# A change to a kernel

A Trainium2 kernel in raw Bass. Each change is traced through the code before it is run; then its result is given, and at the end why.

## The inputs

From the reference program:

~~~python
D_MODEL = 2048
BATCH = 1
SEQ = 256
DEPTH = 2
N_A = DEPTH // 2
N_B = DEPTH - N_A
A_QK_DIM = 128
A_V_DIM = 2 * A_QK_DIM
A_HEADS = D_MODEL // A_V_DIM
A_WIDTH = A_HEADS * A_V_DIM
B_HEAD_DIM = 128
B_HEADS = D_MODEL // B_HEAD_DIM
B_WIDTH = B_HEADS * B_HEAD_DIM
BLOCK = 128
NEG = -1e30
EPS = 1e-5
DN_ALPHA = (2.0 * DEPTH) ** 0.25
DN_BETA = (8.0 * DEPTH) ** -0.25
DEPTH_2 = 1
GRID_W = 64
CTX_LEN = 256
N_MIXERS = 2
S5_GROUP = 16
S5_GROUPS = D_MODEL // S5_GROUP
S5_STATE = 64
S5_DT_MIN = 0.001
S5_DT_MAX = 0.1
HG_HEADS = 16
HG_DK = D_MODEL // HG_HEADS
HG_DV = D_MODEL // HG_HEADS
HG_CHUNK = 32
MLP_HIDDEN = 4 * D_MODEL
NORM_EPS = 1e-6
_drawn_inputs = setup_inputs
def setup_inputs(seed=0):
    out = dict(first_inputs(seed))
    for name, value in second_inputs(seed + 1).items():
        if name != "x":
            out[name + "_2"] = value
    return out
def setup_inputs(seed=0):
    import zlib
    import numpy as np
    out = dict(_drawn_inputs(seed))
    spreads = {}
    factors = {'b_mod': 5.731,
     'a_lam_q1': 7.892,
     'a_lam_k1': 8.0,
     'a_lam_q2': 8.0,
     'a_lam_k2': 6.597,
     'a_subln_g': 25.873,
     'kv_b_mod': 8.0,
     'ctx_2': 83.456,
     'c_ctx_2': 158.848,
     'norm_mix_pre_2': 3.799,
     'norm_mix_post_2': 4.011,
     'norm_mlp_pre_2': 3.584,
     'norm_mlp_post_2': 4.133,
     's5_a_re_2': 200.0,
     's5_a_im_2': 3.732,
     's5_log_dt_2': 4.764,
     's5_b_re_2': 4.348,
     's5_b_im_2': 4.294,
     's5_c_re_2': 4.315,
     's5_c_im_2': 4.269}
    for name, (base, spread) in spreads.items():
        noise = np.random.default_rng([zlib.crc32(name.encode()), seed]).standard_normal(out[name].shape)
        drawn = base * np.exp(spread * noise) if base else spread * noise
        out[name] = __import__('jax').numpy.asarray(drawn.astype(out[name].dtype))
    for name, factor in factors.items():
        out[name] = (out[name] * factor).astype(out[name].dtype)
    return out
~~~

## The kernel

This version passes the check below. Parts that the changes do not touch are left out, as marked.

~~~python
import math
from contextlib import ExitStack
import concourse.bass as bass
from concourse import mybir
F32 = mybir.dt.float32
F32R = mybir.dt.float32r
ALU = mybir.AluOpType
ACT = mybir.ActivationFunctionType
AX = mybir.AxisListType.X
MUL, ADD, SUB, MAX, MIN = ALU.mult, ALU.add, ALU.subtract, ALU.max, ALU.min
D = 2048
KT = 16
# ... lines 13 to 19 left out
GA, GD, GC, GM, GV = (0, 1, 2), (0, 1, 2, 3), (5, 6), (4,), (0, 1, 2, 3, 5, 6)
GL, GT, GO = (0, 1), (2, 3), (2, 3, 5, 6)
class Turns:
    def __init__(self):
        self.at, self.turn, self.had = {}, {}, {}
    def use(self, key, group, dmas=1):
        k = self.turn.get(group, 0)
        self.turn[group] = k + 1
        place = group[k % len(group)]
        self.had[place] = self.had.get(place, 0) + dmas
        self.at[key] = (place, self.had[place])
class Order:
    def __init__(self, sems):
        self.sems, self.n, self.own = sems, {}, None
    def up(self, name):
        self.n[name] = self.n.get(name, 0) + 1
        self.own = (self.sems[name], self.n[name])
        return self.sems[name], 1
# ... lines 38 to 56 left out
N_PRE, NT, NG = 12, 5, 4
# ... lines 58 to 61 left out
FRONT = [(kind, 0, p) for kind in ("wout0", "q", "g", "k", "v", "wout1") for p in range(4)]
GLU = [(kind, 0, p) for p in range(4) for kind in ("value", "gate")]
MLP = [(kind, g, p) for g in range(4) for kind in ("in", "out") for p in range(4)]
STEPS = FRONT + GLU + MLP
N_Q, N_K, N_W1, N_GLU, N_MLP, NS = 4, 12, 20, len(FRONT), len(FRONT) + len(GLU), len(STEPS)
# ... lines 67 to 82 left out
OPERAND = {"pre": 0, N_Q: 1, N_K: 2, N_GLU: 3, N_MLP: 4}
# ... lines 84 to 88 left out
def tables():
    ring, bank = Turns(), Turns()
# ... lines 91 to 117 left out
    for i in range(3):
        bank.use(("cols", i), GA)
    for j in range(8):
        mod(j)
        if j == 4:
            bank.use(("lam",), GA)
# ... lines 124 to 153 left out
    for t in range(21):
        if 0 <= t - 5 < 16:
            bank.use(("ao", t - 5), GC)
        if 0 <= t - 4 < 16:
            bank.use(("at", t - 4), GT)
# ... lines 159 to 164 left out
    for layer in range(2):
        for k in range(8) if layer == 0 else (7,):
            bank.use(("oT", layer, k), (GO, GA)[layer])
        for n in (range(0, N_W1), range(N_W1, N_GLU))[layer]:
            if n in (N_Q, N_K):
                for k in range(8):
                    bank.use(("xt", STEPS[n][0], k), GA)
            if n == N_K:
                bank.use(("zf",), GC)
            step(n)
# ... lines 175 to 184 stand in the diff
            if 0 <= t - 2 < 32:
                bank.use(("ft", t - 2), GT)
            if t < 32:
                bank.use(("fs", t), GL)
            if t in MOD_AT_B:
                mod(MOD_AT_B[t])
            if t in GATE_AT:
                bank.use(("bc", "m1g", GATE_AT[t]), GC)
            if t in TURN_AT_B:
                bank.use(("oT", 1, TURN_AT_B[t]), GT)
# ... lines 195 to 208 left out
    for n in range(N_GLU, NS):
# ... lines 210 to 213 left out
        if n == N_MLP - 1:
            for k in range(8):
                bank.use(("xt", "mlp", k), GA)
    return ring, bank
def build(nc, A, out):
    ctx = ExitStack()
    with ctx:
        ring_t, bank_t = tables()
        names = ["rows", "x", "ctx", "hc", "kk", "lam", "sub", "b", "c", "ar", "ai", "dt", "ms0", "ms1", "cl0", "cl1", "toep", "out", "bcg", "bcb",
                 "zf", "x_out", "x_back", "te0", "te1", "te2", "te3", "st0", "st1", "st2", "p0", "p1", "p2", "p3", "x1",
# ... lines 224 to 230 stand in the diff
        LANDED = [ctx.enter_context(nc.semaphore(f"ring{i}_landed")) for i in range(NSLOT)]
        FILLED = [ctx.enter_context(nc.semaphore(f"bank{i}_filled")) for i in range(7)]
        EMPTIED = [ctx.enter_context(nc.semaphore(f"bank{i}_emptied")) for i in range(7)]
        def landed(*key):
            i, n = ring_t.at[key]
            return LANDED[i], 16 * n
        def filled(*key):
            i, n = bank_t.at[key]
            return FILLED[i], n
        def emptied(*key):
            i, n = bank_t.at[key]
            return EMPTIED[i], n
        def fill(*key):
            return FILLED[bank_t.at[key][0]], 1
        def bank(*key):
            return banks[bank_t.at[key][0]]
        sb = lambda name, n: ctx.enter_context(nc.sbuf_tensor(name, [128, n], F32))
        sbr = lambda name, n: ctx.enter_context(nc.sbuf_tensor(name, [128, n], F32R))
        plain = ExitStack()
# ... lines 250 to 256 stand in the diff
        MODC = sb("MODC", 416)
        st = sb("st", 256)
        cpad = sb("cpad", 512)
        ROWS = sb("mod_rows", 512)
        first = ctx.enter_context(ExitStack())
        sb1 = lambda name, n: first.enter_context(nc.sbuf_tensor(name, [128, n], F32))
        AR = sb1("arena", 28672)
        LT = sb1("LT", 2 * 128 * 17)
        L1, L2 = LT[:, 0:2304], LT[:, 2304:4352]
        MSB = sb1("MSB", 2048)
# ... lines 267 to 271 left out
        first.close()
        second = ExitStack()
        second.enter_context(nc.sbuf_tensor("x_turn", [128, 4096], F32))
        AH, AL, AW = (second.enter_context(nc.sbuf_tensor(n_, [128, 4096], F32R)) for n_ in ("att_hi", "att_lo", "att_w_hi"))
        second.close()
        sb("x_stays", 4096)
        y_mlp = sb("y_mlp", 4096)
        N1 = sb("n1", 4096)
        HH, HL, DH, DL = (sbr(n_, 4096) for n_ in ("in_hi", "in_lo", "hid_hi", "hid_lo"))
        WHI = sbr("w_hi", 4096)
        banks = [ctx.enter_context(nc.psum_tensor(f"bank{i}", [128, 512], F32)) for i in range(8)]
# ... lines 283 to 295 left out
        def slot(*key):
            i = ring_t.at[key][0]
# ... lines 298 to 300 left out
        def chunk_lo(*key):
            i = ring_t.at[key][0]
# ... lines 303 to 338 left out
        ctmp = sm[:, 15 * 128 + 48:15 * 128 + 96]
# ... lines 340 to 344 left out
        def mod_acc(j):
            i = DVE_NO[j] % 2
            return MSB[:, 512 * i:512 * i + 512] if j > 47 else (L2[:, 0:512], L1[:, 1536:2048])[i]
        def mod_base(j):
            return MOD_OFF[MOD_OF[MODS[j][0]]] + MODS[j][1]
        def mod_c(j):
            group = MODS[j][0]
            return slice(1, 3) if group == "m2a" else slice(1, 2) if MOD_OF[group] == "m2" else slice(0, 1)
# ... lines 353 to 356 left out
        smt = [sm[:, i * 128:(i + 1) * 128] for i in range(15)]
# ... lines 358 to 361 left out
        L2v = L2[:, :].rearrange("p (r d t) -> p r d t", r=2, t=8)
# ... lines 363 to 374 left out
        GXB = [sm[:, 0:512], reg(R3 + 2560, 512)]
        def stage(pnl):
            i, before = pnl % 3, pnl // 3
            return sm[:, 512 + 512 * i:1024 + 512 * i], f"st{i}", before
        def proj_dst(pnl):
            which, loc = pnl // 8, pnl % 8
            if which < 2:
                return proj_d[which][:, 512 * loc:512 * loc + 512]
            return proj_d[which].rearrange("p (t n) -> p t n", t=2)[:, loc % 2, 512 * (loc // 2):512 * (loc // 2) + 512]
        distm = L1[:, 0:512].rearrange("p (t s) -> p t s", t=2)
        negm = L1[:, 512:1024].rearrange("p (t s) -> p t s", t=2)
        tri = L1[:, 1024:1536].rearrange("p (t s) -> p t s", t=2)
# ... lines 387 to 395 left out
        t_1, t_2 = sm[:, 512:768], sm[:, 768:1024]
# ... lines 397 to 408 left out
        ss_lat, ss_rows = st[:, 48:50], sm[:, 1152:1168].rearrange("p (t q) -> p t q", t=2)
        to_chunk = sm[:, 1168:1424].rearrange("p (s a t c) -> p s a t c", s=2, a=4, t=2)
        of_row = sm[:, 1696:1704]
# ... lines 412 to 418 left out
        lnG0 = [L2[:, 512 * i:512 * i + 512] for i in range(3)] + [L1[:, 1536:2048]]
        q_shift = st[:, 176:192]
        res_tmp = sm[:, 0:512]
        exb = [MSB[:, 0:512], MSB[:, 1024:1536]]
        wk = [L2[:, 512 * i:512 * i + 512] for i in range(3)] + [L1[:, 1536:2048]]
        wk2 = L2[:, 0:1024].rearrange("p (i x) -> p i x", i=4)
        aT_ = MSB[:, 256:1792].rearrange("p (i x) -> p i x", i=6)
        stat, stat2 = st[:, 128:176], st[:, 128:144]
        ssq_a = st[:, 176:192]
        bs = st[:, 208:256].rearrange("p (t c s) -> p t c s", t=2, c=4)
        def a_p(i):
            return wk[i % 4].rearrange("p (c s) -> p c s", c=2)[:, :, 0:128 * (i % 2 + 1)]
        def a_stat(i):
            return stat[:, 8 * (i % 6):8 * (i % 6) + 8]
        def a_av(i):
            return aT_[:, i % 3 * 2:i % 3 * 2 + 2, :].rearrange("p a b -> p (a b)")
        zw = sm[:, 1792:2048].rearrange("p (k n) -> p k n", k=16)
        bf = sm[:, 1024:1040]
# ... lines 437 to 443 stand in the diff
        Y = reg(12288, 4096).rearrange("p (k q g h) -> p k q g h", k=4, q=8, g=8)
        zT = kmaj(4096)
        def toep_at(i):
            return i // 4 + i % 4 // 2 * 2
        def toep_rows(e):
            return reg(16384 + 2048 * e, 2048)
        def gelu_at(q):
            return reg(4096 + 1024 * q, 1024), reg((12288 if q < 2 else 8192) + 1024 * q, 1024)
        def halved(y, f):
            return y.rearrange("p (r v d) -> p v r d", r=2, v=2)[:, :, :, 32 * f:32 * f + 32]
# ... lines 454 to 468 left out
        PW, PG = HL[:, 1152:1152 + 512 * NT], WHI[:, 0:512 * NG]
        yN = y_mlp[:, :].rearrange("p (t n) -> p t n", t=2)
        aN = N1[:, :].rearrange("p (t n) -> p t n", t=2)
        SQ = sm[:, 0:1024]
        exs = [sm[:, 1024 + 512 * j_:1536 + 512 * j_] for j_ in range(2)]
        ones = st[:, 126:127]
        ssq_g, ssq_x = st[:, 128:136], st[:, 8:12]
        diag = [sm[:, 1024 + 128 * t2:1152 + 128 * t2] for t2 in range(2)]
# ... lines 477 to 479 left out
        row_halves = [(t2, slice(1024 * hf, 1024 * hf + 1024)) for t2 in range(2) for hf in range(2)]
# ... lines 481 to 484 left out
        def whi(h):
            at = AW if h < 8 * N_GLU else DL if h < 8 * N_GLU + 4 else WHI
            return at[:, 1024 * (h % 4):1024 * (h % 4) + 1024].rearrange("p (k n) -> p k n", k=2)
# ... lines 488 to 493 left out
        def tile_hi(i):
            at, n = (PW, NT) if i < 16 * N_PRE else (PG, NG)
            return at[:, 512 * (i % n):512 * (i % n) + 512]
# ... lines 497 to 506 left out
        part_of = [key for key in ring_t.at if key[0] == "mod" and key[-1] < 3 and key[1] not in DVE_MOD]
# ... lines 508 to 521 left out
        def sync_program(sp):
            order = list(ring_t.at)
            held = {}
            def place(*key):
                i = ring_t.at[key][0]
# ... lines 527 to 588 left out
            def step(n):
# ... lines 590 to 592 left out
                elif kind == "out":
# ... lines 594 to 596 left out
            for n in range(N_W1):
# ... lines 598 to 606 left out
            for n in range(N_W1, N_GLU):
# ... lines 608 to 626 left out
            for t2 in range(2):
                sp.wait_ge(S["ln"], 3 + t2)
# ... lines 629 to 664 left out
        def gpsimd_program(g):
# ... lines 666 to 676 left out
            g.memset(ident[:, :], 0.0).then_inc(*o.up("pool"))
            g.wait_ge(*o.own)
            g.affine_select(out=ident[:, :], in_=ident[:, :], compare_op=ALU.not_equal, fill=1.0, base=0,
                            pattern=[[-1, 128]], channel_multiplier=1).then_inc(*o.up("ident"))
# ... lines 681 to 683 left out
            g.dma_start(SUBG[:, :], A["a_subln_g"].to_broadcast([128, 256])).then_inc(S["sub"], 16)
# ... lines 685 to 695 left out
            for i, n in enumerate(("a_lam_q1", "a_lam_k1", "a_lam_q2", "a_lam_k2")):
                g.dma_start(lamv[:, 128 * i:128 * i + 128], A[n].to_broadcast([128, 128])).then_inc(S["lam"], 16)
# ... lines 698 to 726 left out
            def masks():
                g.wait_ge(*filled("proj", 15, 1))
                for t2 in range(2):
# ... lines 730 to 738 left out
                    g.memset(tri[:, t2, :], 1.0).then_inc(*o.up("pool"))
# ... lines 740 to 751 left out
            def norm_rows(l):
                g.dma_start(lnB, A["ln_b"][l:l + 1, :].to_broadcast([128, 2048])).then_inc(S["bcb"], 16)
                g.wait_ge(*filled("oT", l, 7))
                if l == 0:
                    g.dma_start(xv, A["x"][0].rearrange("(t p) n -> p t n", p=128)).then_inc(S["x1"], 16)
                    g.dma_start(L2[:, 0:1536], A["ln_g"][0:1, 0:1536].to_broadcast([128, 1536])).then_inc(S["bcg"], 16)
                    g.dma_start(lnG0[3], A["ln_g"][0:1, 1536:2048].to_broadcast([128, 512])).then_inc(S["bcg"], 16)
                else:
                    g.dma_start(lnG, A["ln_g"][1:2, :].to_broadcast([128, 2048])).then_inc(S["bcg"], 16)
            g.wait_ge(S["on"], 8)
            g.dma_start(zw, A["kv_w"][:, 4096:4112].rearrange("(k p) n -> p k n", p=128)).then_inc(S["zf"], 16)
            g.dma_start(bf, A["kv_b_f"].rearrange("(a n) -> a n", a=1).to_broadcast([128, 16])).then_inc(S["zf"], 16)
            norm_rows(0)
            g.wait_ge(S["ln"], 2)
# ... lines 766 to 774 left out
        def scalar_program(a):
# ... lines 776 to 778 left out
            def copy(dst, src, *to):
                return a.copy(dst, src).then_inc(*(to or o.up("act")))
            def empty(*key):
                o.own = emptied(*key)
                return o.own[0], 1
            def own():
                a.wait_ge(*o.own)
# ... lines 786 to 790 left out
            def turned_in(which, dst, acol_, bcol_, n_scol):
                for k2 in range(1, 8, 2):
                    a.wait_ge(*filled("xt", which, k2))
# ... lines 794 to 800 left out
            def bcast(which, dst, *part):
                for q in part or range(4):
                    a.wait_ge(*filled("bc", which, q))
                    copy(dst[:, 512 * q:512 * q + 512], bank("bc", which, q)[:, :], *empty("bc", which, q))
            def to_T(layer, *part):
                for k2 in part or range(8):
                    a.wait_ge(*filled("oT", layer, k2))
                    if layer == 0:
                        a.wait_ge(S["on"], min(2 * k2 + 2, 8))
# ... lines 810 to 904 left out
            def split_in(which, raw_, acol_, bcol_, n_scol, dst, first=8 * NS):
                for k2 in turned_in(which, raw_, acol_, bcol_, n_scol):
                    if k2 > 1:
                        a.wait_ge(*emptied("xt", which, k2 - 3))
# ... lines 909 to 911 left out
                a.wait_ge(*emptied("xt", which, 6))
# ... lines 913 to 931 left out
            def project(pnl):
                which = pnl // 8
# ... lines 934 to 1017 left out
            for t in range(21):
# ... lines 1019 to 1027 left out
                if 0 <= t - 1 < 16:
                    i = t - 1
                    p, s_ = a_p(i), a_stat(i)
                    a.wait_ge(S["amax"], i + 1)
# ... lines 1032 to 1042 left out
            for n in range(N_W1):
# ... lines 1044 to 1048 left out
                elif n == N_K:
                    a.preload_act_table_set(logs)
                    a.wait_ge(*filled("step", N_K - 1, 1))
                    split_in("k", h_raw["k"], sc1, M("kv", 0), 3, AHk)
                    a.wait_ge(S["zt"], 1)
# ... lines 1054 to 1061 left out
            for t in range(35):
                if 0 <= t - 2 < 32:
                    i = t - 2
                    w_ = 128 * (i % 2 + 1)
# ... lines 1066 to 1069 left out
                if 0 <= t - 1 < 32:
                    i = t - 1
                    p, s_ = wk2[:, i % 4, 0:128 * (i % 2 + 1)], stat2[:, 4 * (i % 4):4 * (i % 4) + 4]
                    a.wait_ge(S["fmax"], i + 1)
# ... lines 1074 to 1086 left out
            for t2 in range(2):
                a.wait_ge(S["ln"], 3 + t2)
# ... lines 1089 to 1173 left out
        def vector_program(v):
            o = Order(S)
            def tt(dst, x, y, op, *to):
                return v.tensor_tensor(dst, x, y, op).then_inc(*(to or o.up("dve")))
            def ts(dst, x, s1, s2, o1, o2, *to):
                if s2 is None:
                    return v.tensor_scalar(dst, x, s1, None, o1).then_inc(*(to or o.up("dve")))
                return v.tensor_scalar(dst, x, s1, s2, o1, o2).then_inc(*(to or o.up("dve")))
            def stt(dst, x, s1, y, o1, o2, *to):
                return v.scalar_tensor_tensor(out=dst, in0=x, scalar=s1, in1=y, op0=o1, op1=o2
                                              ).then_inc(*(to or o.up("dve")))
            def copy(dst, src, *to):
                return v.tensor_copy(dst, src).then_inc(*(to or o.up("dve")))
            def recip(dst, src, *to):
                return v.reciprocal(dst, src).then_inc(*(to or o.up("dve")))
            def empty(*key):
                o.own = emptied(*key)
                return o.own[0], 1
            def own():
                v.wait_ge(*o.own)
# ... lines 1194 to 1202 left out
            def turned_in(which, dst, acol_, bcol_):
                for k2 in range(0, 8, 2):
                    v.wait_ge(*filled("xt", which, k2))
# ... lines 1206 to 1226 left out
            def split_in(which, raw_, acol_, bcol_, hi_, dst, n, first=8 * NS):
                for k2 in turned_in(which, raw_, acol_, bcol_):
                    if k2:
                        v.wait_ge(*emptied("xt", which, k2 - 1))
                        in_lo(dst, hi_, raw_, k2 // 2 - 1, n)
                        w_lo(first + k2 // 2 - 1)
                v.wait_ge(*emptied("xt", which, 7))
# ... lines 1234 to 1281 left out
            def finish(n):
# ... lines 1283 to 1297 left out
                elif kind == "g":
                    for j, b in enumerate(bs_):
                        v.wait_ge(S["gsil"], 2 * p + j + 1)
# ... lines 1301 to 1525 left out
            v.wait_ge(S["ident"], 1)
            v.tensor_reduce(mask16[:, 0:16], ident[:, :].rearrange("p (b h) -> p h b", b=8), AX, ADD).then_inc(*o.up("dve"))
# ... lines 1528 to 1626 left out
            ts(even, even, 512.0, None, MUL, None, *o.up("sq_even"))
# ... lines 1628 to 1677 left out
            for t in range(21):
                if 0 <= t - 3 < 16:
                    i = t - 3
                    p, s_ = a_p(i), a_stat(i)
                    v.wait_ge(S["aexp"], i + 1)
# ... lines 1683 to 1687 left out
                    stt(p[:, 0, :], p[:, 1, :], s_[:, 7:8], p[:, 0, :], MUL, ADD, *o.up("amix"))
                if 0 <= t - 4 < 16:
                    i = t - 4
                    w_ = 128 * (i % 2 + 1)
                    v.wait_ge(*filled("at", i))
                    if i > 2:
                        v.wait_ge(*filled("ao", i - 3))
                    copy(a_av(i)[:, 0:w_], bank("at", i)[:, 0:w_], *empty("at", i))
                if 0 <= t - 1 < 16:
                    i = t - 1
                    h, t2 = i // 2, i % 2
                    w_ = 128 * (t2 + 1)
                    p, s_ = a_p(i), a_stat(i)
                    bv = bank("as", i)[:, :].rearrange("p (c s) -> p c s", c=2)[:, :, 0:w_]
                    v.wait_ge(*filled("as", i))
                    if i > 3:
                        v.wait_ge(*filled("at", i - 4))
# ... lines 1705 to 1707 left out
                    stt(p, distm[:, t2, 0:w_].unsqueeze(1).to_broadcast([128, 2, w_]), -(2.0 ** (-(h + 1))), bv, MUL, ADD,
                        *empty("as", i))
                    own()
                    v.tensor_reduce(s_[:, 0:2], p, AX, MAX, negate=True).then_inc(*o.up("amax"))
# ... lines 1712 to 1714 left out
            ts(ssq_a, ssq_a, 1.0 / 256, 1e-5, MUL, ADD, *o.up("var"))
# ... lines 1716 to 1719 left out
            for h in range(9):
                for t2 in range(2 if h < 8 else 0):
                    oh = oN[0][:, t2, 256 * h:256 * h + 256]
                    stt(oh, oh, rs[:, 2 * h + t2:2 * h + t2 + 1], gN[0][:, t2, 256 * h:256 * h + 256], MUL, MUL,
                        *o.up("on" if t2 else "dve"))
# ... lines 1725 to 1727 left out
            def layer_norm(l):
# ... lines 1729 to 1733 left out
                ts(st[:, 4:6], mv[:, :, 1], 1e-5, None, ADD, None, *o.up("var"))
                newton(st[:, 6:8], st[:, 4:6], st[:, 8:10], 2 + l)
                if l == 0:
                    own()
                    for t2 in range(2):
                        ts(xv[:, t2, :], xv[:, t2, :], mv[:, t2, 0:1], st[:, 6 + t2:7 + t2], SUB, MUL, *o.up("xhat"))
# ... lines 1740 to 1742 left out
                for t2 in range(2):
                    for op, sc_, row in ((SUB, mv[:, t2, 0:1], lnG), (MUL, st[:, 6 + t2:7 + t2], lnB)):
                        own()
                        for hf in range(2):
                            cs = slice(1024 * hf, 1024 * hf + 1024)
                            stt(xv[:, t2, cs], xv[:, t2, cs], sc_, row[:, cs], op, MUL if op is SUB else ADD,
                                *o.up("ln" if hf and op is MUL else "dve"))
            v.memset(ones, 1.0).then_inc(*o.up("ones"))
            for n in range(N_W1):
                if n == N_Q:
# ... lines 1753 to 1755 left out
                    stt(sc1, M("m1", 16), 1.0, C("lng"), ADD, MUL)
                    stt(q_shift, M("m1", 16), 1.0, C("lnb"), ADD, MUL)
# ... lines 1758 to 1761 left out
                elif n == N_K:
                    v.wait_ge(*emptied("xt", "q", 7))
                    v.wait_ge(*filled("step", N_K - 1, 1))
                    own()
                    ts(sc1, M("kv", 16), 1.0, None, ADD, None, *o.up("scol"))
                    split_in("k", h_raw["k"], sc1, M("kv", 0), AHk, ALk, N_K)
                    v.wait_ge(*filled("zf"))
                    v.wait_ge(S["zf"], 32)
                    tt(zz, bank("zf")[:, 0:32].rearrange("p (t h) -> p t h", t=2), bf.unsqueeze(1).to_broadcast([128, 2, 16]), ADD,
                       *empty("zf"))
                    own()
                    ts(tz, zz, -1.0, None, MUL, None)
                    own()
                    tt(tz, tz, zz, MIN, *o.up("zt"))
                    ts(lf, zz, 0.0, None, MIN, None)
                    v.wait_ge(S["zl"], 1)
                    own()
                    tt(lf, lf, tz, SUB, *o.up("lf"))
                round_of(n, n in (N_Q - 1, N_W1 - 1))
                if n == N_K - 1:
# ... lines 1782 to 1791 stand in the diff
                    h, t2 = i // 2, i % 2
                    s_ = stat2[:, 4 * (i % 4):4 * (i % 4) + 4]
                    cs = slice(128 * h, 128 * h + 128)
                    v.wait_ge(S["fexp"], i + 1)
                    recip(s_[:, 2:3], s_[:, 1:2])
                    v.wait_ge(*filled("fo", i))
                    own()
                    stt(oN[1][:, t2, cs], bank("fo", i)[:, 0:128], s_[:, 2:3], gN[1][:, t2, cs], MUL, MUL, *empty("fo", i))
                if 0 <= t - 1 < 32:
                    i = t - 1
                    h, t2 = i // 2, i % 2
                    w_ = 128 * (t2 + 1)
                    p, s_ = wk2[:, i % 4, 0:w_], stat2[:, 4 * (i % 4):4 * (i % 4) + 4]
# ... lines 1805 to 1808 left out
                    stt(p, bank("fs", i)[:, 0:w_], FN[:, t2, h:h + 1], negm[:, t2, 0:w_], ADD, ADD, *empty("fs", i))
                    own()
                    v.tensor_reduce(s_[:, 0:1], p, AX, MAX, negate=True).then_inc(*o.up("fmax"))
                if t - 1 in TURN_AT_B:
                    to_T(1, TURN_AT_B[t - 1])
                if t > 30:
                    w_lo(8 * N_W1 + t - 31)
            to_T(1, 7)
            v.tensor_reduce(of_row, ident[:, :].rearrange("p (c q) -> p q c", q=8), AX, ADD).then_inc(*o.up("dve"))
            v.memset(sm[:, 1168:1424], 0.0).then_inc(*o.up("dve"))
            own()
            for t2 in range(2):
                for a_ in range(4):
                    v.tensor_reduce(to_chunk[:, t2, a_, t2, :], ident[:, :].rearrange("p (c q) -> p c q", q=8), AX, ADD
                                    ).then_inc(*o.up("dve"))
            for n in range(N_W1, N_GLU):
# ... lines 1825 to 1828 left out
            for t2 in range(2):
                ts(ss_rows[:, t2, :], of_row, ss_lat[:, t2:t2 + 1], None, MUL, None, *o.up("ss_rows"))
# ... lines 1831 to 1849 left out
            def gelu_cube(q):
                z, e_ = gelu_at(q)
                v.wait_ge(S["gq"], q + 1)
                ts(e_, e_, 0.044715, 1.0, MUL, ADD)
# ... lines 1854 to 1886 left out
            def row_factors(dst, row, squared, spread_, r):
# ... lines 1888 to 1891 left out
                ts(st[:, 2:4], st[:, 2:4], 1.0 / D, 1e-6, MUL, ADD, *o.up("var"))
# ... lines 1893 to 1895 left out
            def add_scaled(src, i):
                t2, cs = row_halves[i]
                stt(xv[:, t2, cs], src[:, t2, cs], st[:, t2:t2 + 1], xv[:, t2, cs], MUL, ADD, *o.up("xres"))
            def x_factor(t2):
                newton(st[:, 12 + t2:13 + t2], st[:, 2 + t2:3 + t2], st[:, 4 + t2:5 + t2], 6 + t2)
                own()
                ts(diag[t2], ident[:, :], st[:, 12 + t2:13 + t2], None, MUL, None, *o.up("xn"))
            def x_var(t2):
                v.wait_ge(S["xsq"], 2 * t2 + 2)
                ts(st[:, 2 + t2:3 + t2], ssq_x[:, 2 * t2:2 * t2 + 1], ssq_x[:, 2 * t2 + 1:2 * t2 + 2], 1.0 / D, ADD, MUL)
                own()
                ts(st[:, 2 + t2:3 + t2], st[:, 2 + t2:3 + t2], 1e-6, None, ADD, None, *o.up("var"))
# ... lines 1908 to 1917 left out
            stt(pcol, M("m2", 64), 1.0, C("mpre"), ADD, MUL, *o.up("scol"))
# ... lines 1919 to 1930 left out
        def tensor_program(p):
            def mm(dst, l_, r_, start, stop):
                return p.matmul(dst, l_, r_, start=start, stop=stop, skip_group_check=True)
            def tr(dst, src, k=128):
                return p.transpose(dst, src, ident[0:k, 0:k])
            said = {}
            def room(*key):
                i = bank_t.at[key][0]
                if i in said:
                    p.wait_ge(*emptied(*said[i]))
                said[i] = key
# ... lines 1942 to 1962 left out
            def mod_part(j, q):
# ... lines 1964 to 1969 left out
                t.then_inc(*(fill("mod", j) if q == 3 else (S["taken"], 1)))
            def turn_scaled():
                for k2 in range(8):
# ... lines 1973 to 1981 left out
                    t.then_inc(*fill(*key))
            def turn_in(which, src, part=range(8)):
                for k2 in part:
# ... lines 1985 to 1991 left out
                    t.then_inc(*fill(*key))
            def to_T(layer, *part):
                for k2 in part or range(8):
                    key = ("oT", layer, k2)
                    if layer == 0:
                        p.wait_ge(S["on"], k2 + 1)
# ... lines 1998 to 2003 left out
                    t.then_inc(*fill(*key))
            def bcast(which, colap, *part):
                for q in part or range(4):
# ... lines 2007 to 2011 left out
                    t.then_inc(*fill("bc", which, q))
            def multiply(n):
# ... lines 2014 to 2019 left out
                for r in range(8):
# ... lines 2021 to 2033 left out
                    if kind in TURNED:
                        for cb in range(4):
# ... lines 2036 to 2041 left out
                            if r == 7 and cb % 2:
                                t.then_inc(*fill("step", n, cb // 2))
                    else:
                        for j in range(2):
# ... lines 2046 to 2050 left out
                            if r == 7:
                                t.then_inc(*fill("step", n, j))
# ... lines 2053 to 2056 left out
            def pre_tile(i):
# ... lines 2058 to 2065 left out
                for b in range(2):
# ... lines 2067 to 2076 left out
                    if k == 15:
                        t.then_inc(*fill("proj", pn, b))
                if k < 15:
                    t.then_inc(S["tile"], 1)
            p.wait_ge(S["ident"], 1)
            p.wait_ge(S["rows"], 16 * len(row_copies))
            for i in range(3):
                m = min(128, ncol - 128 * i)
                room("cols", i)
                tr(bank("cols", i)[:, 0:m], reg(128 * i, 128)[0:m, :], k=m).then_inc(*fill("cols", i))
            p.wait_ge(S["cact"], 2)
            for j in range(8):
# ... lines 2089 to 2092 left out
                if j == 4:
                    p.wait_ge(S["lam_cols"], 1)
                    room("lam")
                    for i, s_ in enumerate((cr, ci, lbr, lbi)):
                        t = tr(bank("lam")[:, 128 * i:128 * i + 128], s_)
                    t.then_inc(*fill("lam"))
            sums(MOD_END["m0s"])
            turn_in(0, x0, range(6, 8))
            def state(i):
# ... lines 2102 to 2104 left out
                room("st", w, i % 8)
                for j in range(4):
                    h = 4 * h4 + j
                    for g2 in range(2):
                        src = craw[:, r_, g2, h, :] if i >= 8 else braw[:, r_, g2, :, h]
                        t = mm(bank("st", w, i % 8)[64 * g2:64 * g2 + 64, 128 * j:128 * j + 128], src, ident[:, :], True, True)
                t.then_inc(*fill("st", w, i % 8))
            def corners(ch):
                clrv, cliv = (y.rearrange("p (d x) -> p d x", d=8) for y in cl_bufs[ch % 2])
                ko = 0 if ch < 8 else 16
                room("kk", ch)
# ... lines 2116 to 2118 left out
                for i in range(8):
                    dst = bv[32 * (i % 4):32 * (i % 4) + 32, i // 4, :]
                    mm(dst, bd[:, i, 0, :], clrv[:, i, ko:ko + 128], True, False)
                    t = mm(dst, bd[:, i, 1, :], cliv[:, i, ko:ko + 128], False, True)
                t.then_inc(*fill("kk", ch))
# ... lines 2124 to 2134 left out
            def u_turn(run, pc):
                a_, e = pc // 2, pc % 2
                at = slice(32 * a_, 32 * a_ + 32)
# ... lines 2138 to 2140 left out
                room("u", run, pc)
                for j in range(16):
                    t = p.transpose(bank("u", run, pc)[:, 32 * j:32 * j + 32], HT[run][at, e, j, :, :].rearrange("p q h -> p (q h)"),
                                    ident[at, at])
                t.then_inc(*fill("u", run, pc))
            def u_sums(run):
                room("ss", run)
                if run == 0:
                    p.wait_ge(S["sq"], 1)
                    p.wait_ge(S["sq_even"], 1)
                    mm(bank("ss", 0)[:, 0:8], sel[:, :], ssu, True, True).then_inc(*fill("ss", 0))
                else:
                    p.wait_ge(S["ss_rows"], 2)
                    for t2 in range(2):
                        t = mm(bank("ss", 1)[:, 0:8], to_chunk[:, t2].rearrange("p a t c -> p (a t c)"), ss_rows[:, t2, :],
                               t2 == 0, t2 == 1)
                    t.then_inc(*fill("ss", 1))
            p.wait_ge(S["acol"], 1)
            p.wait_ge(S["fu"], 1)
            room("fu")
            for b in range(8):
                t = mm(bank("fu")[:, 64 * b:64 * b + 64], spread[:, b, :, :].rearrange("p q h -> p (q h)"), u_cols, True, True)
            t.then_inc(*fill("fu"))
# ... lines 2164 to 2170 left out
            def v_chunk(key, mv, Uv, d0):
                n = mv.shape[1]
                bv = bank(*key)[:, 0:64 * n].rearrange("p (d r c) -> p d r c", r=2, c=32)
                room(*key)
                for dd in range(n):
                    gp = (d0 + dd) % 64
                    for r_ in range(2):
                        for g2 in range(2):
                            t = mm(bv[64 * g2:64 * g2 + 64, dd, r_, :], mv[:, dd, r_, 64 * g2:64 * g2 + 64],
                                   Uv[:, gp + 64 * g2, :], True, True)
                t.then_inc(*fill(*key))
            for b in range(33):
                if b < 32:
                    p.wait_ge(S["blm"], b + 1)
                    for r in range(2):
                        room("bl", b, r)
                        for j in range(4):
                            t = tr(bank("bl", b, r)[:, 128 * j:128 * j + 128], bls[b % 2][r][:, 128 * j:128 * j + 128])
                        t.then_inc(*fill("bl", b, r))
# ... lines 2190 to 2200 left out
            for t_ in range(21):
                if 0 <= t_ - 5 < 16:
# ... lines 2203 to 2206 left out
                    p.wait_ge(*emptied("at", i))
                    room("ao", i)
                    for s in range(t2 + 1):
                        t = mm(bank("ao", i)[:, 0:256], a_av(i)[:, 128 * s:128 * s + 128], vN[0][:, s, 256 * h:256 * h + 256],
                               s == 0, s == t2)
                    t.then_inc(*fill("ao", i))
                if 0 <= t_ - 4 < 16:
                    i = t_ - 4
                    p.wait_ge(S["amix"], i + 1)
                    room("at", i)
                    for s in range(i % 2 + 1):
                        t = tr(bank("at", i)[:, 128 * s:128 * s + 128], wk[i % 4][:, 128 * s:128 * s + 128])
                    t.then_inc(*fill("at", i))
                if t_ < 16:
                    h, t2 = t_ // 2, t_ % 2
                    w_ = 128 * (t2 + 1)
                    room("as", t_)
                    for c in range(2):
                        t = mm(bank("as", t_)[:, 256 * c:256 * c + w_], qT[0][:, 2 * h + c, 128 * t2:128 * t2 + 128],
                               kT[0][:, 2 * h + c, 0:w_], True, True)
                    t.then_inc(*fill("as", t_))
# ... lines 2228 to 2231 left out
            for n in range(N_W1):
# ... lines 2233 to 2237 left out
                elif n == N_K:
                    p.wait_ge(S["ln"], 2)
                    turn_in("k", xv)
                    p.wait_ge(S["zf"], 32)
                    p.wait_ge(*emptied("xt", "k", 6))
                    p.wait_ge(*emptied("xt", "k", 7))
                    room("zf")
                    for t2 in range(2):
                        for k in range(KT):
                            t = mm(bank("zf")[:, 16 * t2:16 * t2 + 16], h_raw["k"][:, k, 128 * t2:128 * t2 + 128], zw[:, k, :],
                                   k == 0, k == KT - 1)
                    t.then_inc(*fill("zf"))
                multiply(n)
                if n in SUMS_AT:
# ... lines 2252 to 2267 stand in the diff
                    i = t_ - 3
                    h, t2 = i // 2, i % 2
                    p.wait_ge(*emptied("ft", i))
                    room("fo", i)
                    for s in range(t2 + 1):
                        t = mm(bank("fo", i)[:, 0:128], a_av(i)[:, 128 * s:128 * s + 128], vN[1][:, s, 128 * h:128 * h + 128],
                               s == 0, s == t2)
                    t.then_inc(*fill("fo", i))
                if 0 <= t_ - 2 < 32:
                    i = t_ - 2
                    p.wait_ge(S["fexp"], i + 1)
                    room("ft", i)
                    for s in range(i % 2 + 1):
                        t = tr(bank("ft", i)[:, 128 * s:128 * s + 128], wk2[:, i % 4, 128 * s:128 * s + 128])
                    t.then_inc(*fill("ft", i))
                if t_ < 32:
                    h, t2 = t_ // 2, t_ % 2
                    w_ = 128 * (t2 + 1)
                    b = bank("fs", t_)
                    if t_ == 0:
# ... lines 2288 to 2294 stand in the diff
                if t_ in GATE_AT:
                    bcast("m1g", M("m1", 32), GATE_AT[t_])
                if t_ in TURN_AT_B:
                    k2 = TURN_AT_B[t_]
                    p.wait_ge(*emptied("fo", 4 * k2 + 3))
                    to_T(1, k2)
            p.wait_ge(*emptied("fo", 31))
            to_T(1, 7)
            for n in range(N_W1, N_GLU):
                multiply(n)
# ... lines 2305 to 2315 left out
            for f in range(2):
                p.wait_ge(S["step"], 31 * (f + 1))
                for i in range(4):
# ... lines 2319 to 2328 left out
                    room("y", f, i)
                    for j in range(4):
                        out_ = [b[32 * n:32 * n + 32, 128 * j:128 * j + 128] for n in range(4)]
                        for d_ in range(2):
                            for r_ in range(2):
                                for n, (i2, g2) in enumerate(four):
                                    h2 = slice(64 * g2, 64 * g2 + 64)
                                    s_ = Hs[h2, f, 32 * d_:32 * d_ + 32, r_, 4 * i2 + j]
                                    mm(out_[n], s_, cl[i2][h2, d_, j, r_, :], d_ == 0 and r_ == 0, False)
                        for n, (i2, g2) in enumerate(four):
                            t = mm(out_[n], UL[:, 32 * f + 4 * i2 + j + 64 * g2, :], wt[i2][:, 2 * (4 * g4 + j) + g2, :], False, True)
                    t.then_inc(*fill("y", f, i))
                for i in (2, 3):
                    p.wait_ge(*emptied("y", f, i))
                for k in range(4 * f, 4 * f + 4):
                    room("z", k)
                    for q in range(4):
                        t = tr(bank("z", k)[:, 128 * q:128 * q + 128], Y[:, k // 2, 4 * (k % 2) + q, :, :].rearrange("p g h -> p (g h)"))
                    t.then_inc(*fill("z", k))
# ... lines 2348 to 2362 left out
        block = ctx.enter_context(nc.Block())
# ... lines 2364 to 2397 left out
~~~

## The check

Each version is built for the chip and then run in the instruction-level simulator with its race detector on. The run must end, and the outputs must be finite and agree with the reference within bounds. A version can fail by a data race, a semaphore race, a deadlock, NaN or inf, wrong values, a read of memory that it has not written, or a refusal by the build. The simulator fills memory that was never written with NaN and refuses most reads of bytes that still belong to an earlier tile.

## Change 1, to the kernel above

~~~diff
--- before.py
+++ after.py
@@ -175,10 +175,11 @@
             if n == N_Q - 1:
                 for j in MOD_AT_LN:
                     mod(j)
+            if n == N_W1 - 2:
+                for which in ("nFT", "FN"):
+                    bank.use((which,), GA)
         if layer:
             break
-        for n in ("nFT", "FN"):
-            bank.use((n,), GA)
         for t in range(35):
             if 0 <= t - 3 < 32:
                 bank.use(("fo", t - 3), GC)
@@ -224,7 +225,7 @@
                  "dve", "act", "pool",
                  "ident", "cin", "cexp", "cact", "dtexp", "lam_cols", "scol", "mod_sum", "mod_bias", "Bbar", "taken", "half",
                  "tile", "thi", "tlo", "gsig", "bd", "clm", "mask", "lamx", "lame", "acol", "sq", "sq_even", "var", "rs0", "rstd", "u_made", "fu", "ss_rows", "turn_v", "turn_a", "blm",
-                 "amax", "aexp", "amix", "on", "res", "ln", "gsil", "zt", "zl", "lf", "fmax", "fexp", "step",
+                 "amax", "aexp", "amix", "on", "res", "ln", "gsil", "zt", "zl", "lf", "lf3", "fmax", "fexp", "step",
                  "gq", "gx", "gs", "gz", "oth", "hhi", "hlo", "whi", "wlo", "gated", "gsq", "relu2", "hidhi", "hid",
                  "pcol", "xn", "xres", "xsq", "ysq", "xhat", "ones", "dtaken", "dmod"]
         S = {n: ctx.enter_context(nc.semaphore(n)) for n in names}
@@ -250,7 +251,10 @@
         ring = plain.enter_context(nc.sbuf_tensor("ring", [128, NSLOT * SLOTF], F32))
         plain.close()
         ring_r = sbr("ring_lo", NSLOT * SLOTF)
-        sm = sb("sm", 16 * 128)
+        plain = ExitStack()
+        sm = plain.enter_context(nc.sbuf_tensor("sm", [128, 16 * 128], F32))
+        plain.close()
+        sm_r = sbr("sm_r", 16 * 128)
         ident = sb("ident", 128)
         sel = sb("sel", 128)
         cols = sb("cols", 512)
@@ -437,7 +441,8 @@
         lf = sm[:, 1056:1088].rearrange("p (t h) -> p t h", t=2)
         tz = sm[:, 1088:1120].rearrange("p (t h) -> p t h", t=2)
         zz = sm[:, 1120:1152].rearrange("p (t h) -> p t h", t=2)
-        nFT = sm[:, 1408:1664]
+        lf3, one3 = sm[:, 512:704].rearrange("p (t n) -> p t n", t=2), sm_r[0:96, 960:976]
+        nFT, nFT_lo, nFT_rest = sm_r[0:96, 1408:1664], sm_r[0:96, 704:960], L2[0:96, 512:768]
         FN = sm[:, 1664:1696].rearrange("p (t h) -> p t h", t=2)
         VL = reg(20480, 8192).rearrange("p (f k r d) -> p f k r d", f=2, k=32, r=2)
         Hs = reg(4096, 8192).rearrange("p (f k r d) -> p f k r d", f=2, k=64, r=2)
@@ -1782,10 +1787,28 @@
                     mod_bias("kv")
                 elif n == N_K + 4:
                     mod_bias("m1g")
-            v.wait_ge(*filled("nFT"))
-            ts(nFT[0:16, :], bank("nFT")[0:16, 0:256], -1.0, None, MUL, None, *empty("nFT"))
-            v.wait_ge(*filled("FN"))
-            copy(FN, bank("FN")[:, 0:32].rearrange("p (t h) -> p t h", t=2), *empty("FN"))
+                elif n == N_K + 5:
+                    v.memset(lf3, 0.0).then_inc(*o.up("dve"))
+                    ts(one3, ident[0:96, 0:16], 0.0, None, MUL, None)
+                    own()
+                    for g3 in range(3):
+                        copy(lf3[:, :, 32 * g3:32 * g3 + 16], lf)
+                        at = slice(32 * g3, 32 * g3 + 16)
+                        copy(one3[at, :], ident[at, at], *o.up("lf3" if g3 == 2 else "dve"))
+                elif n == N_W1 - 2:
+                    v.wait_ge(*filled("nFT"))
+                    ts(nFT, bank("nFT")[0:96, 0:256], -1.0, None, MUL, None)
+                    own()
+                    stt(nFT_rest, bank("nFT")[0:96, 0:256], -1.0, nFT, MUL, SUB, *empty("nFT"))
+                    own()
+                    copy(nFT_lo, nFT_rest)
+                    own()
+                    tt(nFT_rest, nFT_rest, nFT_lo, SUB)
+                    own()
+                    copy(nFT[32:64, :], nFT_lo[32:64, :])
+                    copy(nFT[64:96, :], nFT_rest[64:96, :])
+                    v.wait_ge(*filled("FN"))
+                    copy(FN, bank("FN")[:, 0:32].rearrange("p (t h) -> p t h", t=2), *empty("FN"))
             for t in range(35):
                 if 0 <= t - 3 < 32:
                     i = t - 3
@@ -2252,16 +2275,17 @@
                     sums(SUMS_AT[n])
                 if n in MOD_AT_STEP:
                     mod(MOD_AT_STEP[n])
-            room("nFT")
-            p.wait_ge(S["lf"], 1)
-            for s in range(2):
-                t = mm(bank("nFT")[0:16, 0:256], lf[:, s, :], tri[:, s, :], s == 0, s == 1)
-            t.then_inc(*fill("nFT"))
-            room("FN")
-            for t2 in range(2):
-                for s in range(t2 + 1):
-                    t = mm(bank("FN")[:, 16 * t2:16 * t2 + 16], tri[:, s, 128 * t2:128 * t2 + 128], lf[:, s, :], s == 0, s == t2)
-            t.then_inc(*fill("FN"))
+                if n == N_W1 - 2:
+                    room("nFT")
+                    p.wait_ge(S["lf3"], 1)
+                    for s in range(2):
+                        t = mm(bank("nFT")[0:96, 0:256], lf3[:, s, :], tri[:, s, :], s == 0, s == 1)
+                    t.then_inc(*fill("nFT"))
+                    room("FN")
+                    for t2 in range(2):
+                        for s in range(t2 + 1):
+                            t = mm(bank("FN")[:, 16 * t2:16 * t2 + 16], tri[:, s, 128 * t2:128 * t2 + 128], lf[:, s, :], s == 0, s == t2)
+                    t.then_inc(*fill("FN"))
             p.wait_ge(*emptied("FN"))
             for t_ in range(35):
                 if 0 <= t_ - 3 < 32:
@@ -2288,7 +2312,7 @@
                         p.wait_ge(*emptied("step", N_W1 - 1, 1))
                     room("fs", t_)
                     mm(b[:, 0:w_], qT[1][:, h, 128 * t2:128 * t2 + 128], kT[1][:, h, 0:w_], True, False)
-                    mm(b[:, 0:w_], ident[0:16, h:h + 1].to_broadcast([16, 128]), nFT[0:16, 0:w_], False, True
+                    mm(b[:, 0:w_], one3[:, h:h + 1].to_broadcast([96, 128]), nFT[:, 0:w_], False, True
                        ).then_inc(*fill("fs", t_))
                 if t_ in MOD_AT_B:
                     mod(MOD_AT_B[t_])
~~~

### Trace

1. The hunks, in order.
- `tables()`: the `nFT` and `FN` bank uses move into the step loop at `n == N_W1 - 2` = 18, group `GA`.
- `names`: adds semaphore `lf3`.
- `sm` is allocated, closed, and overlaid by the float32r `sm_r`, as `ring` is by `ring_r`.
- New views: `lf3` = `sm[:, 512:704]`, `one3` = `sm_r[0:96, 960:976]`, `nFT` = `sm_r[0:96, 1408:1664]`, `nFT_lo` = `sm_r[0:96, 704:960]`, `nFT_rest` = `L2[0:96, 512:768]`.
- Vector: at n = 17 it builds `lf3` and `one3`; at n = 18 it splits the `nFT` bank into three parts and copies `FN`.
- Tensor: the `nFT` and `FN` matmuls move to n = 18 and wait on `lf3` instead of `lf`.
- Tensor: the `fs` bias matmul takes `one3` and `nFT` on 96 partitions.

2. Bank turns. The table loop is `(range(0, N_W1), range(N_W1, N_GLU))[layer]`, so n = 18 occurs only for layer 0. The uses come after `step(18)`, and the tensor program issues them after `multiply(18)`, so `room` sees the same order. Counts per bank are derived from the table. The group of the step banks is left out.

3. Deadlock? Vector increments `lf3` once at n = 17, after `round_of(17)`. Tensor waits for it after `multiply(18)`, so it is met. Vector at n = 18 waits `filled("nFT")` after `round_of(18, ...)`, which is left out; tensor reaches those matmuls before `multiply(19)`. `room("nFT")` waits on an earlier user of a `GA` bank. Should that be a step 18 bank, its emptying lies in the omitted `finish`, so no cycle can be shown from the printed lines.

4. The removed wait `p.wait_ge(S["lf"], 1)`. Vector runs `tt(lf, lf, tz, SUB, *o.up("lf"))` at n = 12. Many later `own()` waits and the n = 17 `own()` precede the copies of `lf`. Tensor reads `lf` for `FN` after `S["lf3"]`, which follows those copies. The read of `tri` moves two steps earlier; `masks()` runs after `filled("proj", 15, 1)`, and the wait that carries it to tensor is not printed.

5. The block at n = 17, by `dve` count c.
- `memset(lf3)` c+1, `ts(one3 ...)` c+2, `own()` waits c+2. Both zero fills are covered before the copies.
- g3 = 0: `lf3[:, :, 0:16]`, `one3[0:16]` from `ident[0:16, 0:16]`. g3 = 1: columns and partitions 32:48. g3 = 2: 64:80.
- The last `lf3` copy increments `dve`, and the last `one3` copy increments `lf3`. The Trainium skill, "PSUM — Partial Sum Buffer", states that the VectorE queue is strict FIFO and that an increment on an engine instruction fires at completion. The tensor wait thus follows the whole block.
- Start partitions 0, 32, 64 are quadrant starts, and input and output share them.
- `lf3` is 192 columns, 2 × 96, all written by the memset.

6. Do the new `sm` bytes still have a user? Columns 512:768 were `t_1`, 512:1024 a `stage` buffer, the latter of the projection phase. `res_tmp` and `GXB[0]` are 0:512. `bf` starts at 1024, `zw` at 1792. `lf3` 512:704, `nFT_lo` 704:960 and `one3` 960:976 are disjoint. `nFT` keeps 1408:1664 and ends where `FN` starts. `SQ` and `exs` belong to the GLU phase and later. After the attention loop, `v.memset(sm[:, 1168:1424], 0.0)` overlaps `nFT` columns 1408:1424 under the name `sm`; it follows `filled("fs", 31)`, the last reader. Every `sm_r` view is written under `sm_r` before it is read.

7. `nFT_rest` is `L2[:, 512:768]`, inside `lnG0[1]` and equal to `wk2[:, 2]`. The gamma DMA landed before `lnG0` is read in the first norm. The readers of `lnG0` are left out; `gpsimd` waits `S["ln"]` 2, and tensor waits the same value at n = 12, so the norm is finished before n = 18. `mod_acc` for j ≤ 47 uses `L2[:, 0:512]` or `L1[:, 1536:2048]`, which are disjoint from it. The next write to these bytes is the `fs` stt for i = 2, on vector, after the `own()` waits of i = 0 and 1. The read by `copy(nFT[64:96, :], ...)` is covered by then.

8. The block at n = 18.
- `ts(nFT, bank ...)` then `own()`; `stt(nFT_rest, bank, -1.0, nFT, MUL, SUB)` has one PSUM input and carries `empty("nFT")`, being the last read of that bank. `own()` then waits on the emptied count.
- `copy(nFT_lo, nFT_rest)`, `own()`, `tt(nFT_rest, nFT_rest, nFT_lo, SUB)` with both inputs at partition 0, `own()`.
- The two copies overwrite `nFT[32:64]` and `nFT[64:96]`; the stt that read `nFT` is long complete. They touch disjoint partitions.
- Do these two copies reach tensor? They increment `dve` only. `copy(FN, ..., *empty("FN"))` follows on the same FIFO queue, and `p.wait_ge(*emptied("FN"))` stands before the attention loop. Here it is the queue order that closes the point.

9. Values. Bank rows 0:16, 32:48, 64:80 each hold the cumulative sum F; the other rows are zero, since the `lf3` padding is zero. All 96 rows are written, so no NaN is read. hi = round(−F), rest = −F − hi, lo = round(rest), rest2 = rest − lo. Column h of `one3` has ones at rows h, 32+h, 64+h, for h = 0..15. The matmul adds hi + lo + round(rest2), which is −F to fp32 accuracy.

10. PSUM groups. `nFT`: s = 0 starts, s = 1 accumulates, 96 partitions × 256 columns in one bank. `FN` groups run in sequence as before, on the next `GA` bank, so vector's read of `nFT` and tensor's write of `FN` use different banks. In `fs` the second matmul accumulates on the same 128 × `w_` region.

11. Operand legality. `one3` and `nFT` are both float32r, both written by vector instructions with a float32r output, K = 96 from partition 0, free size 128 or 256. The stationary operand keeps the zero-step broadcast of the old line, now in float32r. On a broadcast float32r stationary operand, or a float32r matmul closing a group begun by another dtype, the Trainium skill does not say; the printed lines show no violated rule, and this stays open. SBUF use is unchanged by the overlay; one semaphore is added.

12. Weighing. No fault is certain on any schedule. The open points are a build refusal of the float32r broadcast matmul, then the omitted ordering of `tri` and of `round_of(18)`. The riskiest new access is tensor's read of `nFT[32:96]` in the first `fs` matmul, closed by `p.wait_ge(*emptied("FN"))`. The forecast is a pass.

Verdict before the run: it passes the check (chance of passing: 62 in 100).

### Result

The version passed the check. It also gave the right result on a Trainium2 chip.

## Why change 1 passed

A near version read memory that it had not written, or went out of bounds:

~~~text
RuntimeError: Attempt to read data for sbuf tensor sm_r (id: 9) accessed memory that's potentially conflicting with
  - sm (line 255, 
~~~

From that version to this one:

~~~diff
--- before.py
+++ after.py
@@ -1790,5 +1790,5 @@
                 elif n == N_K + 5:
                     v.memset(lf3, 0.0).then_inc(*o.up("dve"))
-                    v.memset(sm[0:96, 960:976], 0.0).then_inc(*o.up("dve"))
+                    ts(one3, ident[0:96, 0:16], 0.0, None, MUL, None)
                     own()
                     for g3 in range(3):
~~~

`sm_r` is allocated over the bytes of the closed `sm`, so one memory has two names. The deciding rule comes from the check's description and the message, not from a skill page: the simulator refuses most reads under one name of bytes last written under the other.

The weak place is `one3 = sm_r[0:96, 960:976]`. The copies `copy(one3[at, :], ident[at, at], ...)` write only partitions 0:16, 32:48 and 64:80, 48 of 96. The `fs` matmul reads `one3[:, h:h + 1]` on all 96. The other 48, partitions 16:32, 48:64 and 80:96, get their value only from the zero fill. `ts(one3, ident[0:96, 0:16], 0.0, None, MUL, None)` writes that fill under `sm_r`, and the `own()` after it orders it before the copies.

The near version filled the same bytes with `v.memset(sm[0:96, 960:976], 0.0)`, under `sm`. The padding rows then belonged to `sm`, which matches the message: a read of `sm_r` "potentially conflicting with" `sm`. The message names no instruction; the reader is likely the first `fs` bias matmul. By the code those bytes hold zeros either way; no chip result of that version is shown.

`nFT` and `nFT_lo` are written whole under `sm_r` before any read. The later `v.memset(sm[:, 1168:1424], 0.0)` retakes columns 1408:1424 only after the last `fs` matmul.

The trace in hindsight. The forecast was right. Step 6 decided it: "Every `sm_r` view is written under `sm_r` before it is read", supported by the zero fill in step 5. Step 12 named the read of `nFT[32:96]` as riskiest; the near run points to the padding rows of `one3`.

Step 4 miscounts: the read of `tri` moves one step earlier, not two, since the matmuls stood after `multiply(19)` and now stand after `multiply(18)`.

The result settles step 11's doubt: the broadcast float32r operand built and was right on the chip. The doubts on `tri` and `round_of(18)` gave no race or deadlock in the simulator.

Left-out lines carried step 3 (`round_of`, `finish`), step 4 (`tri`), step 6 (the phases of `t_1`, `SQ`, `exs`; vector's wait on `filled("fs", 31)`) and step 7 (readers of `lnG0`).

To carry over. When a change overlays a second tensor name on existing SBUF bytes, check for each read under the new name that every partition and column it covers, zero padding included, was last written under that name.
